# A change to a kernel

A Trainium2 kernel in raw Bass. Each change is traced through the code before it is run; then its result is given, and at the end why.

## The inputs

From the reference program:

~~~python
D_MODEL = 1024
BATCH = 1
SEQ = 512
DEPTH = 1
MEM_LEN = 256
HEAD_DIM = 64
ATTN_WIDTH = D_MODEL // 2
N_Q_HEADS = ATTN_WIDTH // HEAD_DIM
N_KV_HEADS = N_Q_HEADS // 4
Q_PER_KV = N_Q_HEADS // N_KV_HEADS
WINDOW = 128
BLOCK = 128
CONV_CH = D_MODEL // 4
CONV_WIDTH = 31
MEM_WIDTH = D_MODEL // 4
N_MEM_HEADS = MEM_WIDTH // HEAD_DIM
MIX_WIDTH = ATTN_WIDTH + CONV_CH + MEM_WIDTH
ROPE_THETA = 500000.0
ROPE_DIM = HEAD_DIM // 4
D_FF = 256 * math.ceil(8 * D_MODEL / 3 / 256)
EPS = 1e-6
Q_COLS = N_Q_HEADS * HEAD_DIM
KV_COLS = N_KV_HEADS * HEAD_DIM
GLU_COLS = 2 * CONV_CH
MQ_COLS = N_MEM_HEADS * HEAD_DIM
IN_COLS = Q_COLS + 2 * KV_COLS + GLU_COLS + MQ_COLS
SPLITS = [Q_COLS, Q_COLS + KV_COLS, Q_COLS + 2 * KV_COLS, Q_COLS + 2 * KV_COLS + GLU_COLS]
DEPTH_2 = 2
N_MIXERS = 2
N_HEADS = 16
N_KV_HEADS_2 = 4
GROUP = N_HEADS // N_KV_HEADS_2
IDX_HEADS = 8
IDX_DIM = 64
TOPK_MAX = 256
Q_BLOCK = 128
ROPE_THETA_2 = 10000.0
CONV_WIDTH_2 = 3
NORM_EPS = 1e-6
def setup_inputs(seed=0):
    out = dict(first_inputs(seed))
    for name, value in second_inputs(seed + 1).items():
        if name != "x":
            out[name + "_2"] = value
    return out
def setup_inputs(seed=0):
    import zlib
    import numpy as np
    out = dict(_drawn_inputs(seed))
    spreads = {}
    factors = {'g_q': 7.972,
     'g_k': 7.877,
     'sinks': 64.0,
     'b_dw': 3.859,
     'g_conv_ln': 2.918,
     'b_conv_ln': 8.0,
     'g_mem': 8.0,
     'g_mq': 8.0,
     'g_mk': 8.0,
     'norm1_g_2': 4.602,
     'norm2_g_2': 7.299,
     'attn_q_norm_g_2': 8.0,
     'attn_k_norm_g_2': 8.0,
     'idx_k_ln_g_2': 8.0,
     'idx_k_ln_b_2': 8.0}
    for name, (base, spread) in spreads.items():
        noise = np.random.default_rng([zlib.crc32(name.encode()), seed]).standard_normal(out[name].shape)
        drawn = base * np.exp(spread * noise) if base else spread * noise
        out[name] = __import__('jax').numpy.asarray(drawn.astype(out[name].dtype))
    for name, factor in factors.items():
        out[name] = (out[name] * factor).astype(out[name].dtype)
    return out
~~~

## The kernel

This version passes the check below. Parts that the changes do not touch are left out, as marked.

~~~python
from contextlib import ExitStack
import math
import numpy as np
import concourse.bass as bass
from concourse import mybir
ALU = mybir.AluOpType
ACT = mybir.ActivationFunctionType
F32 = mybir.dt.float32
F32R = mybir.dt.float32r
BF16 = mybir.dt.bfloat16
I32 = mybir.dt.int32
AX_X = mybir.AxisListType.X
P = 128
T = 512
# ... lines 15 to 19 left out
TT = T // P
MT = M // P
HD = 64
# ... lines 23 to 31 left out
ADA_PER_FFN = 8
# ... lines 33 to 60 left out
class Marks:
    def __init__(self, sem, keys):
        self.sem, self.keys, self.given = sem, list(keys), 0
        self.value = {k: n + 1 for n, k in enumerate(self.keys)}
        assert len(self.value) == len(self.keys)
    def at(self, key):
        assert self.keys[self.given] == key, (key, self.keys[self.given])
        self.given += 1
        return self.sem
def build(nc, A, out):
    ctx = ExitStack()
    with ctx:
        def sem(name):
            return ctx.enter_context(nc.semaphore(name))
# ... lines 75 to 86 left out
        ps = ctx.enter_context(nc.psum_tensor("ps", [P, 8 * T], F32))
# ... lines 88 to 115 left out
        ones = keep("ones", P)
# ... lines 117 to 121 left out
        tiny = keep("tiny", 2)
# ... lines 123 to 129 left out
        qstd = keep("qstd", 8 * 8)
# ... lines 131 to 137 left out
        def bank(n):
            return ps[:, n * T:(n + 1) * T]
# ... lines 140 to 151 left out
        TILES_A = ["g0", "a0", "kA", "g1", "a1", "vA", "qA0", "qA1", "qA2", "qA3", "mq0", "mq1",
                   "mk0", "mk1", "mv0", "mv1"]
        TILES_B = ["ki", "wi", "qi0", "qi1", "qi2", "qi3", "vB0", "vB1", "kB0", "kB1"] + [f"qB{t}" for t in range(8)]
        first_job, at = {}, 0
        for stage, count in (("ffn0", UP_JOBS + DOWN_JOBS), ("mixA", len(TILES_A)), ("outA", KC),
                             ("ffn1", UP_JOBS + DOWN_JOBS), ("mixB", len(TILES_B)), ("outB", KC),
                             ("ffn2", UP_JOBS + DOWN_JOBS), ("mixC", 3 * KC), ("outC", KC),
                             ("ffn3", UP_JOBS + DOWN_JOBS)):
# ... lines 160 to 234 left out
        HEADS = [t for t in TILES_A + TILES_B if has_norm(t) or has_rope(t)]
        NORMS = [t for t in HEADS if has_norm(t) and not is_query(t)]
        SQUARES = [t for t in HEADS if has_norm(t)]
# ... lines 238 to 247 left out
        RINGED = [t for t in HEADS if has_rope(t) and t[0] == "q"]
        h_sq = Marks(sem("h_sq"), SQUARES)
        sq_read = Marks(sem("sq_read"), SQUARES)
# ... lines 251 to 253 left out
        h_rstd = Marks(sem("h_rstd"), NORMS)
# ... lines 255 to 260 left out
        def ring_of(t):
            mine = [u for u in RINGED if (u in TILES_A) == (t in TILES_A)]
            return mine, mine.index(t)
        def before_in_ring(t):
            mine, n = ring_of(t)
# ... lines 266 to 281 left out
        def norm_columns(t, which):
            n = [u for u in NORMS if (u in TILES_A) == (t in TILES_A)].index(t)
            hr, count = (hrA if t in TILES_A else hrB), (2 * MT if t[:2] == "mk" else 2 * TT)
            return hr[:, which * 64 + n * 8:which * 64 + n * 8 + count]
        evac = Marks(sem("evac"), [t for t in TILES_A + TILES_B if is_token_major(t) or t == "ki" or t[0] == "g"])
        TURNED = [t for t in TILES_A + TILES_B if is_token_major(t)]
        v_turned = Marks(sem("v_turned"), TURNED)
        v_done = Marks(sem("v_done"), TURNED)
        def tile_bank(t):
            if t in TILES_B:
                return bank(TILES_B.index(t) % 4)
            m = TILES_A.index(t)
            return bank({0: 0, 1: 1, 2: 3, 3: 5}.get(m, (m + 1) % 2))
        def turn_bank(t):
            return bank(6) if t in TILES_A else tile_bank(t)
# ... lines 297 to 303 left out
        QUERIES = [t for t in TILES_A if is_query(t)], [t for t in TILES_B if is_query(t)]
# ... lines 305 to 311 left out
        def group_of(pair):
            return GROUPS[PAIRS.index(pair) // 2]
        def first_pair(group):
            return PAIRS[2 * GROUPS.index(group)]
# ... lines 316 to 322 left out
        def scores_of(pair, n):
            s = 2 * (PAIRS.index(pair) % 2)
            return ps[:, s * T:(s + 2) * T].rearrange("p (h k) -> p h k", h=2)[:, :, 0:n]
        def small2(what, pair):
            at = 4 * what + 2 * (PAIRS.index(pair) % 2)
            return small[:, at:at + 2]
        def small4(what, group):
            at = 16 + 16 * what + 4 * (GROUPS.index(group) % 4)
# ... lines 331 to 347 left out
        def low_by_pool(group):
            return group[0] == "b" and first_pair(group)[2] < TT - 1
        def kept_turned(group):
            at = (GROUPS.index(group) % 2) * T
# ... lines 352 to 357 left out
        IDX = [(b, h) for b in range(1, TT) for h in range(8)]
        i_score = Marks(sem("i_score"), IDX)
        i_relu = Marks(sem("i_relu"), IDX)
        i_sum = Marks(sem("i_sum"), IDX)
        TOPS = []
        for b in range(1, TT):
# ... lines 364 to 373 stand in the diff
            at = 4 * (m - 6) + 2 * part - 2
            return IDX[max(at, 0):at + 2] if 0 <= at < len(IDX) else []
        def index_step(m):
            return index_slot(m, 0) + index_slot(m, 1)
# ... lines 378 to 380 left out
        d_misc = Marks(sem("d_misc"),
                       ["g0_scaled", "a0_scaled", "onesA", "ident16A", "mask16A", "mem_rstd"] +
                       [("mem", k) for k in range(KC)] +
                       ["qinvA", "qscA", "qnsA", "ctr0", "ctr1", "conv_sqs", "conv_rstd", "conv_n0", "conv_n1", "geff0", "geff1", "shift3", "ki_scaled", "wi_scaled", "onesB", "ident16B", "mask16B", "ki_ctr", "ki_g",
                        "qinvB", "qscB", "qnsB", "shift4", "geff2", "geff3", "shift5", "c_scaled", "z_scaled", "shift6"])
        a_misc = Marks(sem("a_misc"),
                       ["sink8", ("tabA", "sin"), ("tabA", "abs"), ("tabA", "cos"), "mem_std", "mem_hi", "stdA",
                        "conv_sq0", "conv_sq1", "conv_std", "conv_y0", "conv_y1",
                        ("tabB", "sin"), ("tabB", "abs"), ("tabB", "cos"), "stdB"])
        shift_acc = Marks(sem("shift_acc"), [(n, q, k) for n in SHIFTED for q in range(2) for k in range(KC)])
# ... lines 391 to 396 stand in the diff
        def turned_and_kept(pair, pT, width):
            n, at = keys_of(pair), 2 * (PAIRS.index(pair) % 2) * width
            if pair[0] == "dsa":
                return (pT[:, at:at + 2 * width].rearrange("p (h k) -> p h k", h=2)[:, :, 0:n],
# ... lines 401 to 403 left out
        def after(eng, marks, key):
            eng.wait_ge(marks.sem, marks.value[key])
# ... lines 406 to 410 left out
        def _(sp):
# ... lines 412 to 415 left out
            def tile_of(w, n):
                return A[w][bass.ds(n, 1), :, :].rearrange("a p n -> (a p) n")
            def up_tile(n, i, s):
                load(first_job[f"ffn{n}"] + s, i, 4, tile_of(f"{('gate', 'up')[s % 2]}{n}", i * 2 + s // 2))
            def ffn(n):
# ... lines 421 to 427 left out
                with sp.Fori(0, KC) as j:
                    for s in range(4):
                        load(J + UP_JOBS + s, j, 4,
                             A[f"down{n}"][bass.ds(j, 1), :, DOWN_CUTS[s] * P:DOWN_CUTS[s + 1] * P]
                             .rearrange("a p n -> (a p) n"))
            def project(stage, count):
                J = first_job[stage]
                with sp.Fori(0, count // 4) as i:
                    for s in range(4):
                        load(J + s, i, 4, tile_of(WEIGHTS[stage], i * 4 + s))
            sp.dma_start(cols[:, :], A["cols"]).then_inc(consts_in, 16)
            for k in range(KC):
                if k < 2:
                    up_tile(0, 0, k)
                sp.dma_start(chunk(x, k), A["x"][k]).then_inc(x_in[k], 16)
# ... lines 443 to 445 left out
            sp.dma_start(identity[:, :], A["mats"][:, 0:P]).then_inc(identity_in, 16)
            def swap_halves(t):
                if t in TILES_A:
                    sp.wait_ge(swaps_cleared, 1)
                if t in RINGED:
# ... lines 451 to 453 left out
                    if t == "qB7":
                        after(sp, i_sum, IDX[-1])
# ... lines 456 to 459 left out
                half = 8 if t in TILES_A else HD // 2
                for head in range(0, P, HD):
                    for to, of in ((head, head + half), (head + half, head)):
                        sp.dma_start(turned(t)[to:to + half, :], straight(t)[of:of + half, :]).then_inc(rot_sem(t)[0], 16)
            def mixer(tiles, mix, last, weights):
                J = first_job[mix]
                for j in range(len(tiles) + KC):
                    if j < len(tiles):
# ... lines 468 to 470 left out
                        load(J + j, 0, 4, A[weights][j, :, 0:width])
                    else:
                        load(J + j, 0, 4, A[WEIGHTS[last]][j - len(tiles)])
                    due = [t for t in tiles if has_rope(t) and j == tiles.index(t) + {"q": 7, "k": 10 if t == "ki" else 9}[t[0]]]
# ... lines 475 to 489 left out
        def _(pool):
# ... lines 491 to 504 left out
            def ada_steps(n):
                first, last = n * ADA_PER_FFN, (n + 1) * ADA_PER_FFN - 1
# ... lines 507 to 522 left out
            def tables(which, positions, freq, turn):
# ... lines 524 to 526 left out
                pool.dma_start(tab_one.bitcast(I32), A[positions]).then_inc(pos_in, 16)
# ... lines 528 to 553 left out
            pool.dma_start(memx[:, :], A["mem"]).then_inc(stage_in, 16)
            pool.dma_start(matsA[:, :], A["mats"]).then_inc(stage_in, 16)
# ... lines 556 to 559 left out
            for j in range(LEAD, len(TILES_A) + KC):
                split(first_job["mixA"] + j)
                if j == 5:
                    pool.wait_ge(stage_in, 32)
                    pool.tensor_tensor(qA[:, :], memx[:, :], memx[:, :], ALU.mult).then_inc(g_misc.at("mem_sq"), 1)
# ... lines 565 to 573 left out
            def turned_lows():
                for group in GROUPS:
                    if low_by_pool(group):
# ... lines 577 to 579 left out
                        kept = kept_turned(group).rearrange("p (k t) -> p k t", k=2)
                        pool.tensor_tensor(to, kept, f32(high), ALU.subtract).then_inc(g_low.at(group), 1)
# ... lines 582 to 587 left out
            pool.dma_start(matsB[:, :], A["mats"]).then_inc(stage_in, 16)
# ... lines 589 to 603 left out
        def _(pe):
# ... lines 605 to 635 left out
            def first_two(js, n, pairs=1):
                hi, lo = raw_halves(n)
                if n in SHIFTED:
# ... lines 639 to 643 left out
                    mm.then_inc(p_misc.at(f"shift{n}"), 1)
                for pair in range(pairs):
                    last = pair == pairs - 1
# ... lines 647 to 712 left out
            def out_chunk(stage, k, hi, lo, ready, first=False, last=False):
# ... lines 714 to 717 left out
                for s in range(2):
                    mm = product(None, bank(s), [(weights(J + s, k), (hi[k], lo[k]))], first, last)
                    if last:
# ... lines 721 to 728 left out
            def freed(tiles, m):
                if m < 4:
                    return
                t = tiles[m - 4] if tiles is TILES_B else tiles[{4: 1, 5: 0}.get(m, m - 2)]
                if is_token_major(t):
                    after(pe, v_done if tiles is TILES_B else evac, t)
                elif t == "ki" or t[0] == "g":
                    after(pe, evac, t)
                elif t[0] == "a":
                    after(pe, glu_done, t)
                elif is_query(t) or t[:2] == "qi":
# ... lines 740 to 765 left out
            def turn_tile(tiles, m):
                t = tiles[m]
                after(pe, evac, t)
                if tiles is TILES_A and t != "vA":
                    after(pe, v_done, "vA" if t == "mv0" else "mv0")
                source = features_of(t)
                rows, blocks = (8 if t == "wi" else P), (MT if t[:2] == "mv" else TT)
                for q in range(blocks):
                    mm = pe.transpose(turn_bank(t)[:, q * rows:(q + 1) * rows], source[:, q * P:(q + 1) * P],
                                      identity[0:rows, 0:rows])
                mm.then_inc(v_turned.at(t), 1)
            def head_sum(t, mats):
# ... lines 778 to 788 stand in the diff
                        mm = pe.matmul(bank(4 if t[1] == "B" else 7)[:, at:at + 2],
                                       hs[:, (n % 2) * T + b * P:(n % 2) * T + (b + 1) * P], mats[:, P:2 * P:HD],
                                       start=True, stop=True)
                    mm.then_inc(sq_read.at(t), 1)
                    return
                if h_std.value[t] > 1:
                    after(pe, h_std, h_std.keys[h_std.value[t] - 2])
                at = 64 + 8 * (h_std.value[t] - 1)
                for b in range(MT if t[:2] == "mk" else TT):
                    mm = pe.matmul(bank(4)[:, at + 2 * b:at + 2 * b + 2],
                                   hs[:, (n % 2) * T + b * P:(n % 2) * T + (b + 1) * P], mats[:, P:2 * P:HD],
                                   start=True, stop=True)
                mm.then_inc(sq_read.at(t), 1)
            def head_spread(t):
                after(pe, h_rstd, t)
                if t == "kA":
                    after(pe, evac, "g1")
                if t == "mk0":
                    after(pe, d_misc, ("mem", KC - 1))
                elif h_normed.value[t] > 1:
                    after(pe, h_normed, h_normed.keys[h_normed.value[t] - 2])
                rstd = norm_columns(t, 1)
                for b in range(MT if t[:2] == "mk" else TT):
                    for half in range(2):
                        mm = pe.matmul(bank(5)[half * HD:(half + 1) * HD, b * P:(b + 1) * P],
                                       rstd[:, 2 * b + half:2 * b + half + 1].to_broadcast([P, HD]), identity[:, :],
                                       start=True, stop=True)
                mm.then_inc(h_spread.at(t), 1)
            def attention(pairs, score, turn, values, sums, std, beside_exp):
                for u in range(len(pairs) + 5):
                    if u == 2:
                        after(pe, a_misc, std)
# ... lines 821 to 831 left out
            def pair_score(pair, q_of, k_of, ident, mask):
                X, n = PAIRS.index(pair), keys_of(pair)
# ... lines 834 to 836 left out
                for half in range(2):
                    rows = slice(half * HD, (half + 1) * HD)
# ... lines 839 to 849 left out
            def pair_turn(pair, p, width, mats):
                X, n = PAIRS.index(pair), keys_of(pair)
                if X >= 1:
                    kept_before(PAIRS[X - 1])
                for half, to in enumerate(turned_places(pair)):
                    after(pe, u_exp, pair + (half,))
                    at = (2 * (X % 2) + half) * width
                    for c in range(n // P):
                        mm = pe.transpose(to[:, c * P:(c + 1) * P], p[:, at + c * P:at + (c + 1) * P], mats[:, 0:P])
# ... lines 859 to 861 left out
            def pair_values(pair, pT, width, values_of):
                X, n = PAIRS.index(pair), keys_of(pair)
                group = group_of(pair)
                G = GROUPS.index(group)
# ... lines 866 to 877 left out
            def group_turn(group):
                G = GROUPS.index(group)
                osb, mats = (osbA, matsA) if group[0] == "a" else (osbB, matsB)
# ... lines 881 to 883 left out
                elif G >= 1:
                    after(pe, g_lo, GROUPS[G - 1])
                for c in range(2):
                    at = (2 * (G % 2) + c) * P
                    mm = pe.transpose(bank(7)[:, c * P:(c + 1) * P], osb[:, at:at + P], mats[:, 0:P])
# ... lines 889 to 895 left out
            def betweenA(m, part):
                if part == 0 and m >= 2 and TILES_A[m - 2] in h_normed.value:
                    head_spread(TILES_A[m - 2])
                if part == 0 and is_token_major(TILES_A[m - 1]):
                    turn_tile(TILES_A, m - 1)
                if part == 0 and has_norm(TILES_A[m - 1]):
                    head_sum(TILES_A[m - 1], matsA)
                if part == 0 and m == 6:
                    after(pe, g_misc, "mem_sum")
                    for q in range(MT):
                        mm = pe.matmul(bank(7)[:, 64 + q:65 + q], qA[:, q * P:(q + 1) * P], ones[:, 0:1],
                                       start=True, stop=True)
                    mm.then_inc(p_misc.at("mem_total"), 1)
                if part == 1 and m == 7:
# ... lines 910 to 914 left out
                    mm.then_inc(p_misc.at("mem_spread"), 1)
            for m in range(2, len(TILES_A)):
                tile_job(TILES_A, "mixA", m, 1, betweenA)
            betweenA(len(TILES_A), 0)
            def sumsA(u):
                if u == LATE_TAPS + 2:
                    after(pe, d_conv, (CONV_A - 1, 1))
# ... lines 922 to 934 stand in the diff
                    for b in range(TT):
                        mm = pe.matmul(bank(5)[:, b * P:(b + 1) * P],
                                       hrA[:, 64 + 32 + b:64 + 32 + b + 1].to_broadcast([P, P]), identity[:, :],
                                       start=True, stop=True)
                    mm.then_inc(p_misc.at("conv_spread"), 1)
                    for k in range(1, 4):
                        out_chunk("outA", k, oA_hi, oA_lo, ("a", 2 * k + 1))
            def scoreA(pair):
                kind, j, b = pair
                if PAIRS_A.index(pair) == 1:
                    after(pe, d_conv, (LEAVES_BANK[1], 1))
                if b == 0 and kind == "win":
                    after(pe, h_roped, f"qA{j}")
# ... lines 948 to 951 left out
                if kind == "win":
                    n, lo = (P, 0) if b == 0 else (2 * P, (b - 1) * P)
                    pair_score(pair, lambda rows: qA[rows, j * T + b * P:j * T + (b + 1) * P],
# ... lines 955 to 971 left out
            out_chunk("outA", 5, oA_hi, oA_lo, "c1", last=True)
# ... lines 973 to 976 left out
            def index_pair(pair):
                I = IDX.index(pair[0])
# ... lines 979 to 982 left out
                after_nth(pe, i_relu, I - 1)
                for half, (b, h) in enumerate(pair):
                    n = (b + 1) * P
                    rows = slice(half * HD, (half + 1) * HD)
                    pe.matmul(bank(6 + half)[:, 0:n], qi[rows, (h // 2) * T + b * P:(h // 2) * T + (b + 1) * P],
                              ki[rows, 0:n], start=True, stop=True).then_inc(i_score.at((b, h)), 1)
            def betweenB(m, part):
                if part == 0 and m == 5:
                    head_spread("ki")
                if part == 0 and TILES_B[m - 2] in h_normed.value and m > 4:
                    head_spread(TILES_B[m - 2])
                if part == 0 and m == 3:
                    after(pe, evac, "ki")
                    pe.matmul(bank(6), matsB[:, P:2 * P], kraw[:, :], start=True, stop=True)\
                        .then_inc(p_misc.at("ki_total"), 1)
# ... lines 998 to 1051 left out
        def _(act):
# ... lines 1053 to 1068 left out
            def norm(n, shift):
# ... lines 1070 to 1081 left out
                for k in range(KC):
# ... lines 1083 to 1087 left out
                    act.activation(chunk(h_hi, k), chunk(tmp, k % (2 if n == 0 else 3)), ACT.Identity, bias=shift[:, k:k + 1])\
# ... lines 1089 to 1092 left out
            def tables(which, sign):
                after(act, g_misc, (which, "clamp"))
                act.activation(tab_sin, tab_one, ACT.Sin, scale=sign).then_inc(a_misc.at((which, "sin")), 1)
                act.activation(tab_two, tab_one, ACT.Abs).then_inc(a_misc.at((which, "abs")), 1)
                after(act, a_misc, (which, "abs"))
                act.activation(tab_cos, tab_two, ACT.Sin, bias=tiny[:, 1:2], scale=-1.0)\
                    .then_inc(a_misc.at((which, "cos")), 1)
            def ffn(n, shift, next_gain=None):
                norm(2 * n, shift)
                J = first_job[f"ffn{n}"]
                def up(i, first=False):
                    for s in range(4):
# ... lines 1105 to 1107 left out
                        elif not (first and s == 0):
# ... lines 1109 to 1113 left out
                        elif first and s % 2 == 0 and u < RAW_PAIRS.get(2 * n, 0):
# ... lines 1115 to 1117 left out
                            else:
                                act.activation(chunk(tmp, u), chunk(tmp, u), ACT.Silu, bias=shift_out(2 * n, 0))\
                                    .then_inc(silu_done, 1)
                        elif s % 2 == 0:
# ... lines 1122 to 1128 left out
                def down(i, last):
                    for s in range(8):
                        if not (last and s >= 8 - LEAD):
# ... lines 1132 to 1155 left out
                        raw_high(i * 4 + s, next_gain, r)
            def exp_table():
                act.activation(token_std[:, 0:1], flat[:, 0:1], ACT.Exp)
            def head_square(t, hs, src=None):
# ... lines 1160 to 1167 stand in the diff
                act.activation(dest, tile_bank(t), ACT.Copy, scale=gain).then_inc(h_scaled.at(t), 1)
            def head_gain(t, gain, dest):
                if t == "kB0":
                    after(act, v_turned, "vB1")
                W = M if t[:2] == "mk" else T
                act.activation(dest, tile_bank(t)[:, 0:W], ACT.Copy, scale=gain).then_inc(h_gained.at(t), 1)
            def keep_tile(t, m, dest, scale=1.0):
                after(act, v_turned, t)
                of = turn_bank(t)[:, 0:{"mv": M, "wi": TT * 8}.get(t[:2], T)]
                if t != "wi":
                    of = of.rearrange("p (h d) -> p h d", d=HD)
                act.activation(dest, of, ACT.Copy, scale=scale).then_inc(v_done.at(t), 1)
# ... lines 1180 to 1187 stand in the diff
                std = norm_columns(t, 0)
                at = 64 + 8 * (h_std.value[t] - 1)
                act.activation(std, bank(4)[:, at:at + std.shape[-1]], ACT.Sqrt, bias=tiny[:, 0:1], scale=1.0 / HD)\
                    .then_inc(h_std.at(t), 1)
            def exp_pair(pair, p, width, qsc):
                X, n = PAIRS.index(pair), keys_of(pair)
# ... lines 1194 to 1196 left out
                for half in range(2):
                    at = (2 * (X % 2) + half) * width
                    act.activation(p[:, at:at + n], scores_of(pair, n)[:, half, :], ACT.Exp,
                                   bias=small2(1, pair)[:, half:half + 1], scale=qsc[:, q + half:q + half + 1])\
                        .then_inc(u_exp.at(pair + (half,)), 1)
            def keep_turned(pair, pT, width):
                X, n = PAIRS.index(pair), keys_of(pair)
# ... lines 1204 to 1206 left out
            def sink_exp(group):
                after(act, s_shift, PAIRS[2 * GROUPS.index(group) + 1])
                act.activation(small4(0, group), small4(0, group), ACT.Exp).then_inc(s_exp.at(group), 1)
            def group_high(group):
# ... lines 1211 to 1213 left out
                if low_by_pool(group):
                    if group == ("b", 0):
                        after(act, h_roped, "qB7")
                    before = [g for g in GROUPS[:GROUPS.index(group)] if low_by_pool(g)]
# ... lines 1218 to 1233 left out
            act.activation(sink8[:, :], col("sinks", 0, 8), ACT.Copy).then_inc(a_misc.at("sink8"), 1)
# ... lines 1235 to 1251 left out
            head_square("kA", hsA)
            after(act, d_misc, "g0_scaled")
            act.activation(sig[:, :], sig[:, :], ACT.Sigmoid).then_inc(evac.at("g0"), 1)
            for m in range(2, len(TILES_A) + 1):
                t = TILES_A[m - 1]
                act.wait_ge(job_done, J + m + RING)
                if has_norm(t) and t != "kA":
                    head_square(t, hsA)
                if is_query(t):
                    head_scale(t, col("g_q" if t[0] == "q" else "g_mq"), straight(t) if t[0] == "q" else chunk(mq, int(t[2])))
                elif t == "kA":
                    head_gain(t, col("g_k"), straight(t))
                elif t[:2] == "mk":
                    head_gain(t, col("g_mk"), chunk(mk, int(t[2]), M))
                elif t in ("vA", "mv0", "mv1"):
# ... lines 1267 to 1270 left out
                    act.activation(features_of(t), tile_bank(t)[:, 0:T if t == "vA" else M], ACT.Copy)\
                        .then_inc(evac.at(t), 1)
                elif t == "g1":
                    after(act, glu_done, "a0")
# ... lines 1275 to 1280 stand in the diff
                    keep_tile(t, m - 1, values_place(vA, 0, 2 * TT))
                if t[:2] == "mv":
                    keep_tile(t, m - 1, values_place(mv, int(t[2]) * 2 * MT, 2 * MT))
                if m == 6:
                    after(act, p_misc, "mem_total")
                    act.activation(hrA[:, 40:40 + MT], bank(7)[:, 64:64 + MT], ACT.Sqrt, bias=tiny[:, 0:1], scale=1.0 / D)\
                        .then_inc(a_misc.at("mem_std"), 1)
                if m == 9:
                    after(act, d_misc, ("mem", KC - 1))
                    act.activation(mh_hi[:, :], memx[:, :], ACT.Copy).then_inc(a_misc.at("mem_hi"), 1)
                if m == 13:
                    query_std("A", 8 * len(QUERIES[0]))
            def conv_part(u):
                if u in (LATE_TAPS + 5, LATE_TAPS + 6):
                    for c in [u - LATE_TAPS - 5]:
                        after(act, d_misc, f"ctr{c}")
                        act.activation(chunk(hsA, c), chunk(conv, c), ACT.Square).then_inc(a_misc.at(f"conv_sq{c}"), 1)
                if u == 25:
                    after(act, p_misc, "conv_var")
                    act.activation(hrA[:, 32:32 + TT], bank(5)[:, 0:TT], ACT.Sqrt, bias=tiny[:, 0:1], scale=1.0 / (2 * P))\
                        .then_inc(a_misc.at("conv_std"), 1)
                if u == 26:
                    for c in range(2):
                        after(act, d_misc, f"conv_n{c}")
                        act.activation(chunk(conv, c), chunk(conv, c), ACT.Silu, bias=col("cln_b", c))\
                            .then_inc(a_misc.at(f"conv_y{c}"), 1)
                if u == 27:
                    for c in range(2):
                        after(act, a_misc, f"conv_y{c}")
# ... lines 1310 to 1318 left out
            act.activation(kraw[:, :], kraw[:, :], ACT.Identity, bias=shift_out(3, 0)).then_inc(evac.at("ki"), 1)
            lead(J + 1)
            for m in range(2, len(TILES_B) + 1):
                t = TILES_B[m - 1]
                act.wait_ge(job_done, J + m + RING)
                if has_norm(t):
                    head_square(t, hsB)
                if t[:2] in ("qB", "qi"):
                    head_scale(t, col("g_q2") if t[:2] == "qB" else 1.0, straight(t))
                elif t[:2] == "kB":
                    head_gain(t, col("g_k2"), straight(t))
                elif t == "wi":
                    after(act, d_misc, "wi_scaled")
                    act.activation(features_of(t), features_of(t), ACT.Identity, bias=shift_out(3, 1)[0:8, :])\
                        .then_inc(evac.at(t), 1)
                else:
# ... lines 1335 to 1340 stand in the diff
                if m == 3:
                    keep_tile("wi", 1, wi[:, :], WI_SCALE)
                if t[:2] == "vB":
                    keep_tile(t, m - 1, values_place(vB, int(t[2]) * 2 * TT, 2 * TT))
                if m == 4:
                    head_std("ki")
                if t in h_std.value:
                    head_std(t)
                for b, h in index_step(m):
                    n = (b + 1) * P
                    I = IDX.index((b, h))
                    after(act, i_score, (b, h))
                    after_nth(act, i_sum, I - 2)
                    act.activation(relu[:, (I % 2) * T:(I % 2) * T + n], bank(6 + I % 2)[:, 0:n], ACT.Relu)\
                        .then_inc(i_relu.at((b, h)), 1)
            query_std("B", 8 * len(QUERIES[1]))
# ... lines 1357 to 1362 left out
            for i in range(2):
                for q in range(12):
# ... lines 1365 to 1367 left out
                    if (i, q) == (0, 0):
                        after(act, d_misc, "c_scaled")
                        act.activation(chunk(c_sb, 0), chunk(c_sb, 0), ACT.Identity, bias=shift_out(5, 0)).then_inc(c_done, 1)
                    elif role == 0:
# ... lines 1372 to 1380 left out
        def _(dve):
# ... lines 1382 to 1597 left out
            def narrow(which, mats, ident, mask):
                at = MATS["mask"][0]
                dve.tensor_copy(ident[:, :], mats[:, 0:P]).then_inc(d_misc.at("ident16" + which), 1)
                dve.tensor_copy(mask[:, :], mats[:, at:at + 2 * P]).then_inc(d_misc.at("mask16" + which), 1)
            def head_rstd(t):
                after(dve, h_std, t)
                dve.reciprocal(norm_columns(t, 1), norm_columns(t, 0)).then_inc(h_rstd.at(t), 1)
# ... lines 1605 to 1624 left out
            def query_inverse(which, count, qsc, qns):
                after(dve, a_misc, "std" + which)
                dve.reciprocal(qinv[:, 0:count], qstd[:, 0:count]).then_inc(d_misc.at("qinv" + which), 1)
                after(dve, d_misc, "qinv" + which)
                dve.tensor_scalar(qsc[:, 0:count], qinv[:, 0:count], SCALE, None, ALU.mult)\
                    .then_inc(d_misc.at("qsc" + which), 1)
                dve.tensor_scalar(qns[:, 0:count], qinv[:, 0:count], -SCALE, None, ALU.mult)\
                    .then_inc(d_misc.at("qns" + which), 1)
# ... lines 1633 to 1664 left out
            def group_norm(group, osb):
# ... lines 1666 to 1675 left out
                else:
                    dve.reciprocal(inverse, out_[:, :, HD:HV].rearrange("p u d -> p (u d)")).then_inc(o_inv.at(group), 1)
                after(dve, o_inv, group)
                after_nth(dve, o_turned, G - 2)
                dve.tensor_tensor(osb[:, (G % 2) * 2 * P:(G % 2 + 1) * 2 * P].rearrange("p (u d) -> p u d", d=HD),
                                  out_[:, :, 0:HD], inverse.unsqueeze(2).to_broadcast([P, 4, HD]), ALU.mult)\
# ... lines 1682 to 1696 left out
            dve.memset(ones[:, :], 1.0).then_inc(job_done, RING)
            dve.memset(tiny[:, 0:1], EPS).then_inc(w_lo_done, RING)
            dve.memset(tiny[:, 1:2], math.pi / 2).then_inc(hid_done, 2)
# ... lines 1700 to 1741 left out
            for m in range(2, len(TILES_A) + 1):
                t = TILES_A[m - 1]
                if t == "a0":
# ... lines 1745 to 1750 left out
                    ones_beside(vA, 2 * TT)
                    ones_beside(mv, 4 * MT).then_inc(d_misc.at("onesA"), 1)
                if t == "a1":
                    after(dve, evac, "g1")
# ... lines 1755 to 1762 stand in the diff
                    after(dve, a_misc, "mem_std")
                    dve.reciprocal(hrA[:, 64 + 40:64 + 40 + MT], hrA[:, 40:40 + MT]).then_inc(d_misc.at("mem_rstd"), 1)
                for step, c in taps[done:done + TAPS_AT.get(m, 0)]:
                    conv_tap(step, c)
                done += TAPS_AT.get(m, 0)
                if ropes_at(TILES_A, m) == ["kA"]:
                    after(dve, a_misc, ("tabA", "cos"))
                for r in ropes_at(TILES_A, m):
                    head_rope(r, ropA, kA[:, :] if r == "kA" else chunk(qA, int(r[2])))
                if m == 8:
                    after(dve, p_misc, "mem_spread")
# ... lines 1774 to 1776 left out
                n = TILES_A[m - 2]
                if n in h_normed.value:
                    head_norm(n, straight(n) if n == "kA" else chunk(mk, int(n[2]), M))
                if m == 14:
                    query_inverse("A", 8 * len(QUERIES[0]), qscA, qnsA)
            def conv_part(u):
                if 1 <= u <= LATE_TAPS:
                    conv_tap(CONV_A - LATE_TAPS - 1 + u, 1)
                if u in (LATE_TAPS + 4, LATE_TAPS + 5):
                    after(dve, p_misc, "conv_total")
                    for c in [u - LATE_TAPS - 4]:
                        dve.scalar_tensor_tensor(chunk(conv, c), bank(5), -1.0 / (2 * P), chunk(conv, c), ALU.mult,
                                                 ALU.add).then_inc(d_misc.at(f"ctr{c}"), 1)
                if u == LATE_TAPS + 7:
                    after(dve, a_misc, "conv_sq1")
                    dve.tensor_tensor(chunk(hsA, 0), chunk(hsA, 0), chunk(hsA, 1), ALU.add).then_inc(d_misc.at("conv_sqs"), 1)
                if u == 26:
                    after(dve, a_misc, "conv_std")
                    dve.reciprocal(hrA[:, 64 + 32:64 + 32 + TT], hrA[:, 32:32 + TT]).then_inc(d_misc.at("conv_rstd"), 1)
                    after(dve, p_misc, "conv_spread")
# ... lines 1797 to 1804 left out
            after(dve, a_misc, "sink8")
# ... lines 1806 to 1814 left out
            def index_sum(b, h):
                n = (b + 1) * P
                I = IDX.index((b, h))
# ... lines 1818 to 1820 left out
                after(dve, i_relu, (b, h))
# ... lines 1822 to 1842 left out
            ones_beside(vB, 4 * TT).then_inc(d_misc.at("onesB"), 1)
            narrow("B", matsB, ident16B, mask16B)
            done = 0
            for m in range(2, len(TILES_B) + 1):
                if m == 2:
                    after(dve, p_misc, "ki_total")
                    dve.scalar_tensor_tensor(kraw[:, :], bank(6), -1.0 / HD, kraw[:, :], ALU.mult, ALU.add)\
                        .then_inc(d_misc.at("ki_ctr"), 1)
                n = "ki" if m == 4 else TILES_B[m - 2]
                if n in h_rstd.value and m > 4:
                    head_rstd(n)
                if m == 4:
                    after(dve, a_misc, ("tabB", "cos"))
# ... lines 1856 to 1858 left out
                if m == 4:
                    head_rstd("ki")
                for part in range(2):
                    rounds = TOPS_AT.get(m, (0, 0))[part]
                    for b, r in ROUND_LIST[done:done + rounds]:
                        take_top(b, r)
                    done += rounds
                    for b, h in index_slot(m, part):
                        index_sum(b, h)
                if n in h_normed.value and m > 3:
                    head_norm(n, straight(n))
# ... lines 1870 to 1876 stand in the diff
            project("outB", 4, modc[:, 2 * KC:3 * KC], geff[:, KC:2 * KC])
            ffn(2, geff[:, KC:2 * KC], modc[:, 3 * KC:4 * KC], modc[:, 5 * KC:6 * KC], geff[:, 2 * KC:3 * KC])
            norm(5, geff[:, 2 * KC:3 * KC], modc[:, 6 * KC:7 * KC])
            for l in range(2):
                dve.memset(zc[:, l * (PAD_B + T):l * (PAD_B + T) + PAD_B], 0.0)
# ... lines 1882 to 1923 left out
def matrices():
# ... lines 1925 to 1927 left out
    for p in range(P):
        head, d = p // HD, p % HD
        m[p, P + head * HD:P + (head + 1) * HD] = 1.0
        for width, theta, n in ((16, 500000.0, 0), (HD, 10000.0, 1)):
# ... lines 1932 to 1946 left out
def heads_apart(w, axis, order):
    w = np.moveaxis(np.asarray(w), axis, 0)
    w = w.reshape((-1, HD) + w.shape[1:])[order]
    return np.moveaxis(w.reshape((-1,) + w.shape[2:]), 0, axis)
def layout(v):
    a = {}
    mats, freq = matrices()
    a["mats"] = mats
# ... lines 1955 to 2016 left out
~~~

## The check

Each version is built for the chip and then run in the instruction-level simulator with its race detector on. The run must end, and the outputs must be finite and agree with the reference within bounds. A version can fail by a data race, a semaphore race, a deadlock, NaN or inf, wrong values, a read of memory that it has not written, or a refusal by the build. The simulator fills memory that was never written with NaN and refuses most reads of bytes that still belong to an earlier tile.

## Change 1, to the kernel above

~~~diff
--- before.py
+++ after.py
@@ -364,10 +364,10 @@
             TOPS += [(b, "tri")] + [(b, r, s) for r in range(ROUNDS) for s in ("max", "take")] + [(b, "mask")]
         top = Marks(sem("top"), TOPS)
         ROUND_LIST = [(b, r) for b in range(1, TT) for r in range(ROUNDS)]
-        TOPS_AT = {8: (0, 1), 9: (4, 1), 10: (5, 2), 11: (4, 1), 12: (0, 2), 13: (3, 0), 14: (3, 0), 15: (3, 0), 16: (3, 0),
-                   17: (1, 0)}
+        TOPS_AT = {8: (0, 1), 9: (4, 1), 10: (5, 2), 11: (4, 1), 12: (0, 2), 13: (3, 0), 14: (3, 0), 15: (2, 0), 16: (2, 0)}
+        TOPS_IN_PAIRS = {5: 1, 6: 1, **{u: 1 for u in range(7, 21)}, 21: 1, 22: 1}
         TOP_EARLY = sum(before + between for before, between in TOPS_AT.values())
-        TAPS_AT = {2: 3, 3: 3, 4: 6, 5: 6, 6: 5, 7: 6, 8: 3, 9: 5, 10: 5, 11: 5, 12: 4}
+        TAPS_AT = {2: 3, 3: 3, 4: 6, 5: 6, 6: 5, 7: 6, 8: 3, 9: 5, 10: 5, 11: 4, 12: 3}
         LATE_TAPS = 2 * CONV_A - sum(TAPS_AT.values())
         LEAVES_BANK = [CONV_A - 1, CONV_A - LATE_TAPS - 1]
         def index_slot(m, part):
@@ -391,6 +391,11 @@
         g_misc = Marks(sem("g_misc"), [("tabA", s) for s in ["pos"] + TAB] + ["mem_sq", "mem_sum4", "mem_sum2", "mem_sum"] +
                        [("tabB", s) for s in ["pos"] + TAB])
         p_misc = Marks(sem("p_misc"), ["mem_total", "mem_spread", "conv_total", "conv_var", "conv_spread", "shift3", "ki_total", "shift4", "shift5", "shift6"])
+        TURNED_SQUARES = [t for t in SQUARES if t[:2] == "qA" or t in ("qB2", "qB3", "qB4", "qB5")]
+        sq_kept = Marks(sem("sq_kept"), TURNED_SQUARES)
+        def squares_of(t):
+            at = (h_sq.value[t] - 1) % 2 * T
+            return (hsA if t in TILES_A else hsB)[:, at:at + T]
         def query_column(pair):
             kind, j, b = pair
             return (j + 4 if kind == "mem" else j) * 2 * TT + b * 2
@@ -778,11 +783,23 @@
                 after(pe, h_sq, t)
                 n = h_sq.value[t] - 1
                 hs = hsA if mats is matsA else hsB
+                if t in TURNED_SQUARES:
+                    if t == "qA0":
+                        after(pe, a_misc, "mem_std")
+                    elif t == "qB2":
+                        after(pe, i_relu, IDX[-1])
+                    else:
+                        after(pe, sq_kept, TURNED_SQUARES[TURNED_SQUARES.index(t) - 1])
+                    for b in range(TT):
+                        mm = pe.transpose(bank(6 if t[1] == "B" else 7)[:, b * P:(b + 1) * P],
+                                          squares_of(t)[:, b * P:(b + 1) * P], mats[:, 0:P])
+                    mm.then_inc(sq_read.at(t), 1)
+                    return
                 if is_query(t):
                     if t == "qB0":
                         after(pe, h_std, "kB1")
-                    if t == "qA0":
-                        after(pe, a_misc, "mem_std")
+                    if t in ("mq0", "qB6"):
+                        after(pe, sq_kept, {"mq0": "qA3", "qB6": "qB5"}[t])
                     q = QUERIES[t[1] == "B"].index(t)
                     for b in range(TT):
                         at = q * 2 * TT + b * 2
@@ -922,13 +939,11 @@
                     for c in range(2):
                         mm = pe.matmul(bank(5), ones[:, :], chunk(conv, c), start=c == 0, stop=c == 1)
                     mm.then_inc(p_misc.at("conv_total"), 1)
-                if LATE_TAPS + 9 <= u < LATE_TAPS + 9 + TT:
-                    b = u - LATE_TAPS - 9
-                    if b == 0:
-                        after(pe, d_misc, "conv_sqs")
-                    mm = pe.matmul(bank(5)[:, b:b + 1], hsA[:, b * P:(b + 1) * P], ones[:, 0:1], start=True, stop=True)
-                    if b == TT - 1:
-                        mm.then_inc(p_misc.at("conv_var"), 1)
+                if u == LATE_TAPS + 9:
+                    after(pe, d_misc, "conv_sqs")
+                    for b in range(TT):
+                        mm = pe.matmul(bank(5)[:, b:b + 1], hsA[:, b * P:(b + 1) * P], ones[:, 0:1], start=True, stop=True)
+                    mm.then_inc(p_misc.at("conv_var"), 1)
                 if u == len(PAIRS_A) + 2:
                     out_chunk("outA", 0, oA_hi, oA_lo, ("a", 1), True)
                     after(pe, d_misc, "conv_rstd")
@@ -1160,8 +1175,17 @@
                 n = h_sq.value[t] - 1
                 W = M if t[:2] == "mk" else T
                 after_nth(act, sq_read, n - 2)
+                if n >= 2 and SQUARES[n - 2] in TURNED_SQUARES:
+                    after(act, sq_kept, SQUARES[n - 2])
                 act.activation(hs[:, (n % 2) * T:(n % 2) * T + W], tile_bank(t)[:, 0:W] if src is None else src,
                                ACT.Square).then_inc(h_sq.at(t), 1)
+            def keep_squares(t):
+                after(act, sq_read, t)
+                turned_, first = bank(6 if t[1] == "B" else 7), QUERIES[t[1] == "B"].index(t) * 2 * TT
+                for n in range(2 * TT):
+                    kept = act.activation(squares_of(t)[:, n * HD:(n + 1) * HD], turned_[:, n * HD:(n + 1) * HD], ACT.Identity,
+                                          accum_out=qstd[:, first + n:first + n + 1])
+                kept.then_inc(sq_kept.at(t), 1)
             def head_scale(t, gain, dest):
                 if t in RINGED and before_in_ring(t):
                     after(act, h_sin, before_in_ring(t))
@@ -1180,8 +1204,14 @@
             def values_place(v, first, count):
                 return v[:, first * HV:(first + count) * HV].rearrange("p (h d) -> p h d", d=HV)[:, :, 0:HD]
             def query_std(which, count):
+                mine = [QUERIES[which == "B"].index(t) for t in TURNED_SQUARES if t[1] == which]
+                first, last = 2 * TT * mine[0], 2 * TT * (mine[-1] + 1)
+                after(act, sq_kept, {"A": "qA3", "B": "qB5"}[which])
+                act.activation(qstd[:, first:last], qstd[:, first:last], ACT.Sqrt, bias=tiny[:, 0:1], scale=1.0 / HD)
                 after(act, sq_read, QUERIES[which == "B"][-1])
-                act.activation(qstd[:, 0:count], bank(4 if which == "B" else 7)[:, 0:count], ACT.Sqrt, bias=tiny[:, 0:1],
+                if first:
+                    act.activation(qstd[:, 0:first], bank(4)[:, 0:first], ACT.Sqrt, bias=tiny[:, 0:1], scale=1.0 / HD)
+                act.activation(qstd[:, last:count], bank(4 if which == "B" else 7)[:, last:count], ACT.Sqrt, bias=tiny[:, 0:1],
                                scale=1.0 / HD).then_inc(a_misc.at("std" + which), 1)
             def head_std(t):
                 after(act, sq_read, t)
@@ -1275,6 +1305,8 @@
                     act.activation(sig[:, :], tile_bank(t), ACT.Sigmoid).then_inc(evac.at(t), 1)
                 if m < len(TILES_A):
                     lead(J + m)
+                if t in TURNED_SQUARES:
+                    keep_squares(t)
                 if t in h_std.value:
                     head_std(t)
                 if t == "vA":
@@ -1335,6 +1367,8 @@
                     act.activation(features_of(t), tile_bank(t), ACT.Copy).then_inc(evac.at(t), 1)
                 if m < len(TILES_B):
                     lead(J + m)
+                if t in TURNED_SQUARES:
+                    keep_squares(t)
                 if m == 3:
                     after(act, d_misc, "ki_ctr")
                     head_square("ki", hsB, src=kraw[:, :])
@@ -1755,8 +1789,10 @@
                     dve.wait_ge(job_done, J + m + RING)
                     dve.tensor_tensor(glu[:, PAD_A + T + PAD_A:2 * (PAD_A + T)], sig[:, :], tile_bank(t),
                                       ALU.mult).then_inc(glu_done.at(t), 1)
-                if TILES_A[m - 2] in h_rstd.value:
+                if TILES_A[m - 2] in h_rstd.value and TILES_A[m - 2] != "mk0":
                     head_rstd(TILES_A[m - 2])
+                if m == 12:
+                    head_rstd("mk0")
                 if m == 6:
                     narrow("A", matsA, ident16A, mask16A)
                 if m == 7:
@@ -1870,7 +1906,8 @@
             def topB(u):
                 if u == 1:
                     head_rope("qB7", ropB, chunk(qB, 7))
-                for b, r in ROUND_LIST[TOP_EARLY + u - 7:TOP_EARLY + u - 6] if u >= 7 else []:
+                at = TOP_EARLY + sum(n for v, n in TOPS_IN_PAIRS.items() if v < u)
+                for b, r in ROUND_LIST[at:at + TOPS_IN_PAIRS.get(u, 0)]:
                     take_top(b, r)
             query_inverse("B", 8 * len(QUERIES[1]), qscB, qnsB)
             attention(PAIRS_B, qnsB, pTB, T, osbB, topB)
~~~

### Trace

1. The diff, hunk by hunk.
 - `TOPS_AT` loses 13:1, 14:0, 15:1, 16:1, 17:1 style entries (checked in step 8). `TOPS_IN_PAIRS` is new. `TAPS_AT` drops one tap each at 11 and 12.
 - New `TURNED_SQUARES`, semaphore `sq_kept` and `squares_of` (slots of hsA/hsB).
 - PE `head_sum`: eight tiles are transposed into bank 7 (A) or 6 (B), with new waits.
 - PE `sumsA`: the four conv_var matmuls go into one step.
 - ACT `head_square` has a new wait. `keep_squares` is new and accumulates into qstd. `query_std` is split and two call sites are added.
 - DVE: `head_rstd("mk0")` moves from m=14 to m=12. `topB` is indexed from the table.

2. Numbering. Norm tiles in order are kA, qA0-3, mq0, mq1, mk0, mk1, ki, kB0, kB1, qB0-7, so n = 0, 1-4, 5, 6, 7, 8, 9, 10, 11, 12-19, taking ki as normed through `head_square("ki", ...)`. `squares_of` uses (value-1)%2, the slot that `head_square` writes: qA0 slot 1, qA1 slot 0, qB2 (n=14) slot 0, qB5 (n=17) slot 1.

3. Does the in-place write of `keep_squares` race with PE? It overwrites the square slot, but first `after(act, sq_read, t)` waits for the transposes, whose increment rides on the last. The next writer of the slot is tile n+2, on ACT, after `after(act, sq_kept, SQUARES[n - 2])`. qA2 waits for qA0, mq1 (n=6) for qA3 and qB7 (n=19) for qB5. Each `sq_kept` increment is issued one or two iterations earlier on the same queue, so there is no self-block.

4. Bank 7 in A. mem_total sits at columns 64:66 and is read by mem_std at ACT m=6; qA0's transposes cover all 512 columns, after `after(pe, a_misc, "mem_std")`. qA1 waits for sq_kept qA0, and so on; mq0 waits for qA3 before its small sums at 32:40, mq1 at 40:48. Could mem_spread live in bank 7? Its lines are left out. Before the change qA1's sums wrote bank 7 with no wait on the DVE reads of mem_spread, and `head_spread("mk0")`, which writes bank 5, waits on `("mem", KC - 1)`; that places it in bank 5. The later group transposes into bank 7 follow the stdA wait at u=2.

5. Bank 6 in B. Index scores alternate between banks 6 and 7. `index_slot` gives IDX[22:24] at m=12, part 0. qB2 is TILES_B[12], so its head_sum is at m=13 and waits for `i_relu` of IDX[-1], which ACT issues in its m=12 iteration. That needs i_score from PE at m=12 and i_sum of I=21 from DVE m=11: no cycle, as far as the printed lines go (the caller of index_pair is left out). qB3 to qB5 chain through sq_kept. Values in attention come after stdB, which ACT issues behind all of keep_squares. qB6 and qB7 go to bank 4 at 48:64, qB0 and qB1 at 0:16; the other norm sums there start at 64.

6. Does the arithmetic match? The transpose puts token t of block b on a partition and feature f at b*128+f. Chunk n of 64 columns is block n//2, head n%2. The sum lands at q*8+n, the old position q*2*TT+2b+half. For A, first=0, last=32, and bank 7 gives 32:48. For B, first=16, last=48, and bank 4 gives 0:16 and 48:64. All 48 and 64 columns of qstd are written before the reciprocal. The operands are legal: transposes of fp32 squares into fp32 PSUM with a `[P, P]` identity as in `group_turn`, and ACT reads PSUM and writes SBUF. The accumulator output is one column per partition; the Trainium skill's activation table page says it adds fp32 results along the free dim, which gives the sum of squares. Sqrt then uses scale 1/HD and EPS as before.

7. Ordering of qstd. The in-place Sqrt reads columns of earlier ACT accumulations, behind `after(act, sq_kept, ...)` on the last tile; the increment is on the eighth activation, and the PSUM page calls the ScalarE queue strict FIFO. `std` is signalled by the last Sqrt, with the others ahead of it on that queue. B's first write to qstd follows A's DVE reciprocal through attention A, whose exponentials need qsc and the shifts made from it.

8. Top rounds. Old early sum: 1+5+7+5+2+3+3+3+3+1 = 33, then one per u from 7. New: 1+5+7+5+2+3+3+2+2 = 30, plus 18 in pairs (u=5 to 22), total 48. With three blocks that is ROUNDS = 16, and the old code reached index 47 at u=21. The slices now give 30 at u=5, 31 at u=6, 32 at u=7 and 47 at u=22: contiguous, none twice. Block 2 ends at u=6, block 3 at u=22. If pairs run block by block, eight each, block 2 scores from u=16 and block 3 from u=24, so PE never needs a mask that DVE makes at or after its own step. The order of PAIRS_B and the wait in scoreB are left out. Block 2's index scores now live up to u=6; whether they share bytes with an attention buffer is not printed.

9. Taps. The sum falls from 51 to 49. With width 31 in two chunks, LATE_TAPS goes from 11 to 13. Late steps are 31-13-1+u, so u=1 gives 18 and u=13 gives 30; the early ones of chunk 1 end at 17, the new `LEAVES_BANK[1]`. Then PE conv_total u=15, DVE ctr 17 and 18, ACT squares 18 and 19, conv_sqs 20, PE conv_var 22, ACT conv_std 25. Left spread over four steps, the last column would have come at u=25, close to the reader; bundled, it is at 22. The wait on conv_sqs also covers the DVE reads of bank 5.

10. Does `head_rstd("mk0")` at m=12 close a cycle? DVE waits for h_std mk0, from ACT m=13, which needs head_sum at PE m=13 and job 12. Those need mem from DVE m=8, g1 and a1 evacuations from earlier, and head_scale of qA3 at ACT m=10, which waits for h_sin of an earlier tile in the ring. Is that rope before DVE m=12? `ropes_at` is left out. In B the loop ends at m=18 and only qB7 (index 17) is roped afterwards, so qB6 (16) is roped by 18; a uniform lag of index+2 puts qA1 at 9 and qA3 at 11, ahead of 12. Taps at m=12 and later are awaited by other engines only in attention.

11. Weighing. No certain fault is found. The remaining doubts are hidden aliasing or waits around the later top rounds, and the rope position against the moved reciprocal. The riskiest new access is the full-bank transpose into bank 7 or 6; `after(pe, sq_kept, ...)`, with mem_std and i_relu for the first tiles, closes it. The version is expected to pass.

Verdict before the run: it passes the check (chance of passing: 82 in 100).

### Result

The version passed the check. It also gave the right result on a Trainium2 chip.

## Why change 1 passed

A near version failed with a data race:

~~~text
PsumBankConflict: PSUM bank conflict (core 0): PE WRITE(ps) and the earlier Activation READ(ps) both use PSUM bank 4, partitions 0-31, and nothing orders them: the earlier instruction is Activation instruction #654 and engine PE is only synchronized with Activation instructions through #651.
Prior Instruction I-8139 : ACT Activation out=[dt.float32@qstd_set:[[64, 128], [1, 16]]] in=[dt.float32@ps_set+2048:[[4096, 128], [1, 16]], dt.float32@tiny_set:[[2, 128], [1, 1]], 0.015625, 0] func=ActivationFunctionType.Sqrt 
[cut]
~~~

From that version to this one:

~~~diff
--- before.py
+++ after.py
@@ -1209,7 +1209,7 @@
                 after(act, sq_kept, {"A": "qA3", "B": "qB5"}[which])
                 act.activation(qstd[:, first:last], qstd[:, first:last], ACT.Sqrt, bias=tiny[:, 0:1], scale=1.0 / HD)
+                after(act, sq_read, QUERIES[which == "B"][-1])
                 if first:
                     act.activation(qstd[:, 0:first], bank(4)[:, 0:first], ACT.Sqrt, bias=tiny[:, 0:1], scale=1.0 / HD)
-                after(act, sq_read, QUERIES[which == "B"][-1])
                 act.activation(qstd[:, last:count], bank(4 if which == "B" else 7)[:, last:count], ACT.Sqrt, bias=tiny[:, 0:1],
                                scale=1.0 / HD).then_inc(a_misc.at("std" + which), 1)
~~~

The easiest break is the bank 4 read in `query_std`. In B, the sums of qB0 and qB1 (columns 0:16) and of qB6 and qB7 (48:64) go to bank 4, while the turned squares of qB2 to qB5 go to bank 6 and are summed into qstd. So `first` is 16, and ACT reads bank 4 columns 0:16 in a separate Sqrt.

`after(act, sq_kept, ...)` for qB5 does not cover that read: it says nothing of PE's sums for qB6 and qB7. `after(act, sq_read, QUERIES[which == "B"][-1])` does. It waits for qB7's last matmul, and qB6's come earlier on PE. The kernel before the change read 0:64 behind the same wait.

The near version put this wait below the `if first:` read. Its message names an ACT Sqrt of 16 columns at ps+2048, that is bank 4 columns 0:16, and a PE write to the same bank. The PE write is likely one of qB7's sums. The columns are disjoint, but the message names the bank and partitions 0-31, the PSUM page counts by bank and 32-partition quadrant, and that page reports collisions on trn2 even at disjoint columns. In A, `first` is 0 and the extra read is absent.

The trace in hindsight. The forecast was right. Steps 3 to 7 carried it, with the slot waits, the bank 7 and bank 6 chains and the column map. Step 7 ordered only qstd; no step asked whether PE still writes bank 4 during the 0:16 read, though step 5 had placed qB6 and qB7 there. Step 1 is false: "loses 13:1, 14:0, 15:1, 16:1, 17:1 style entries"; in fact 13 and 14 are unchanged, 15 and 16 go from (3, 0) to (2, 0), and 17 is removed. Steps 4, 8 and 10 rested on left-out lines or a guess: where mem_spread lies, the order of PAIRS_B, and `ropes_at`. The run settles the doubts about aliasing and the moved reciprocal for this version.

To carry over: when a PSUM read is split so that one part covers finished columns, check that every later write by another engine to that bank and 32-partition quadrant, even at other columns, is either covered by the read's wait or itself waits for the read.
